# A change to a kernel

A Trainium2 kernel in raw Bass. Each change is traced through the code before it is run; then its result is given, and at the end why.

## The inputs

From the reference program:

~~~python
D_MODEL = 1024
BATCH = 1
SEQ = 256
DEPTH = 1
DEC_BATCH = 8
DEC_SEQ = 1
PAST_LEN = 2048
PAGE_SIZE = 128
SSD_HEADS = 16
SSD_HEADDIM = 64
SSD_D = SSD_HEADS * SSD_HEADDIM
SSD_GROUPS = 2
D_STATE = 128
CONV_W = 4
CONV_DIM = SSD_D + 2 * SSD_GROUPS * D_STATE
SSD_CHUNK = 64
HG_HEADS = 8
HG_DK = 128
HG_DV = 128
HG_D = HG_HEADS * HG_DV
HG_CHUNK = 32
D_MIX = SSD_D + HG_D
IN_SPLITS = (SSD_D, CONV_DIM, SSD_HEADS, HG_HEADS * HG_DK, HG_HEADS * HG_DK, HG_D, HG_D)
IN_COLS = sum(IN_SPLITS)
N_EGROUPS = 4
EXPERTS_PER_GROUP = 4
N_EXPERTS = N_EGROUPS * EXPERTS_PER_GROUP
EXPERT_FF = 512
TOP_K = 2
PLE_DIM = 256
EPS = 1e-6
kernel_name = 'hybrid_ssd_hgrn2_hmoe_decode_step'
~~~

The reference program's inputs, by name, type and shape:

~~~text
x_prompt: float32 [1, 256, 1024]
x_sample: float32 [8, 1, 1024]
state_ssm: float32 [1, 8, 16, 64, 128]
state_conv: float32 [1, 8, 3, 1536]
state_hgrn: float32 [1, 8, 8, 128, 128]
p_prompt: float32 [1, 1, 256, 256]
p_sample: float32 [1, 8, 1, 256]
norm_mix_w: float32 [1, 1024]
w_in: float32 [1, 1024, 6672]
conv_w: float32 [1, 4, 1536]
conv_b: float32 [1, 1536]
dt_bias: float32 [1, 16]
a_log: float32 [1, 16]
d_skip: float32 [1, 16]
ssd_norm_w: float32 [1, 1024]
lb_logits: float32 [2, 1024]
hg_norm_w: float32 [1, 1024]
w_out: float32 [1, 2048, 1024]
norm_ffn_w: float32 [1, 1024]
w_router_group: float32 [1, 1024, 4]
b_router_group: float32 [1, 4]
w_router_expert: float32 [1, 1024, 16]
b_router_expert: float32 [1, 4, 4]
w_exp_gate: float32 [1, 16, 1024, 512]
w_exp_up: float32 [1, 16, 1024, 512]
w_exp_down: float32 [1, 16, 512, 1024]
norm_ple_w: float32 [1, 1024]
w_ple_gate: float32 [1, 1024, 1024]
w_ple_proj: float32 [1, 256, 1024]
final_norm_w: float32 [1024]
~~~

## The kernel

This version passes the check below. Parts that the changes do not touch are left out, as marked.

~~~python
from contextlib import ExitStack
import concourse.bass as bass
import numpy as np
from concourse import mybir
ALU = mybir.AluOpType
ACT = mybir.ActivationFunctionType
AX = mybir.AxisListType
F32 = mybir.dt.float32
P = 128
D = 1024
NP_, NS = 256, 8
T = NP_ + NS
KT = D // P
H, HD, N = 16, 64, 128
G = 2
SD = H * HD
CONV = SD + 2 * G * N
# ... lines 18 to 26 stand in the diff
P_X, P_Q, P_F, P_V, P_G, P_Z = 0, 12, 20, 28, 36, 44
# ... lines 28 to 34 stand in the diff
    i = np.arange(P)
    row, col = i[:, None], i[None, :]
    c = np.zeros((P, K_N), np.float32)
    c[:, K_ID:K_ID + P] = row == col
    c[:, K_CAUSAL:K_CAUSAL + P] = row <= col
    c[:, K_ONES:K_ONES + P] = 1.0
    c[:, K_ONES + P:K_ONES + 2 * P] = row <= col
    c[:, K_AFTER:K_AFTER + P] = row > col
    for a in range(LEVELS):
        x = row ^ col
# ... lines 45 to 50 stand in the diff
        self.at = {}
    def add(self, *name):
# ... lines 53 to 60 stand in the diff
        a.add("xT", ft)
    v.add("prm")
    v.add("prmD")
# ... lines 64 to 68 left out
    for tt in range(2):
        for half in range(2):
# ... lines 71 to 85 left out
    for tt in range(2):
        for half in range(2):
            a.add("vtok", tt, half)
    for half in range(2):
        a.add("vs", half)
    for h in range(HH):
        for tt in range(2):
# ... lines 93 to 98 left out
    v.add("os")
# ... lines 100 to 102 left out
        v.add("on", h)
    for c in range(KT):
# ... lines 105 to 121 stand in the diff
    for i in range(2):
        a.add("pT", i)
# ... lines 124 to 127 left out
    for tt in range(3):
        for half in range(2):
            a.add("out", tt, half)
    return a, v
def build(nc, ins, outs, consts):
    ja, jv = make_jobs()
    ds = bass.ds
    def dram(name, shape):
# ... lines 136 to 141 stand in the diff
    w_pp = ins["w_ple_proj"][0].rearrange("(k p) c -> p k c", p=P)
    ctx = ExitStack()
    with ctx:
        def sb(name, shape):
            return ctx.enter_context(nc.sbuf_tensor(name, shape, F32))
        def sem(name):
            return ctx.enter_context(nc.semaphore(name))
        K = sb("K", [P, K_N])
        ident = K[:, K_ID:K_ID + P]
        ones = K[:, K_ONES:K_ONES + P]
        xT = sb("xT", [P, KT, T])
        hT = sb("hT", [P, KT, T])
        sq = sb("sq", [P, KT, T])
        prm = sb("prm", [P, R_N + 8])
        rstd = sb("rstd", [P, 2, T])
        arena = sb("arena", [P, ARENA])
        used = [0]
        def carve(*shape, at=None):
            if at is not None:
                used[0] = at
            n = int(np.prod(shape))
            v = arena[:, used[0]:used[0] + n]
            used[0] += n
            assert used[0] <= ARENA, used[0]
            if len(shape) == 1:
                return v
            names = "abcd"[:len(shape)]
            return v.rearrange(f"p ({' '.join(names)}) -> p {' '.join(names)}",
# ... lines 170 to 179 stand in the diff
        CBm = carve(G, 384)
        AM = carve(2, H, P)
# ... lines 182 to 198 left out
        KL = carve(2, NP_)
# ... lines 200 to 202 left out
        stage_h = carve(HH, DV)
        S2 = carve(2, HH, DV)
# ... lines 205 to 222 stand in the diff
        def small(*shape):
            n = int(np.prod(shape))
            v = smalls[:, sm[0]:sm[0] + n]
            sm[0] += n
            assert sm[0] <= 900
# ... lines 228 to 252 left out
        lbe = small(3, HH)
        dpair = small(2)
# ... lines 255 to 263 stand in the diff
        a_full, a_took = sem("a_full"), sem("a_took")
        v_full, v_took = sem("v_full"), sem("v_took")
        ld_k = sem("ld_k")
        ld_x = sem("ld_x")
        ld_p = sem("ld_p")
        ld_s = sem("ld_s")
# ... lines 270 to 276 stand in the diff
        sp = sem("softplus")
        dt_ready = sem("dt_ready")
# ... lines 279 to 285 left out
        xds_ready = sem("xds_ready")
        u1_ready, u1_used = sem("u1_ready"), sem("u1_used")
# ... lines 288 to 293 stand in the diff
        vs_out, vb_in = sem("vs_out"), [sem("vb_in0"), sem("vb_in1")]
        s2_in = [sem("s2_in0"), sem("s2_in1")]
        s2_new, s2_out = sem("s2_new"), [sem("s2_out0"), sem("s2_out1")]
        s2_pe = sem("s2_pe")
        u2_ready = sem("u2_ready")
# ... lines 299 to 308 stand in the diff
        @block.sync
        def _(eng):
            eng.dma_start(K[:, :], consts).then_inc(ld_k, 16)
            for i, (t0, n) in enumerate(TOK):
                src = ins["x_prompt"][0, t0:t0 + n] if i < 2 else ins["x_sample"][:, 0]
                eng.dma_start(xtok[0:n, i], src).then_inc(ld_x, 16)
            def w_group(slot, group, col, after):
                if after is not None:
                    eng.wait_ge(a_full, after)
                eng.dma_start(W[:, slot].rearrange("p (k c) -> p k c", k=KT),
                              w_in[:, :, col]).then_inc(w_slot[slot], 16)
# ... lines 320 to 326 left out
            for g in range(2):
                w_group((11 + g) % 2, None, slice(C_Z + 512 * g, C_Z + 512 * g + 512),
                        PROJ0 + 4 * (10 + g))
            for g in range(4):
                if g < 2:
                    eng.wait_ge(a_full, PROJ0 + 4 * (12 + g))
                else:
# ... lines 334 to 359 stand in the diff
                eng.dma_start(dst, ostage[0:n, tt]).then_inc(o_store, 16)
            eng.wait_ge(o_store, 48)
        @block.gpsimd
        def _(eng):
            for r, name, rows in ((R_CW, "conv_w", 48), (R_CB, "conv_b", 12), (R_SN, "ssd_norm_w", 8),
# ... lines 365 to 369 left out
                eng.dma_start(prow[r:r + rows], src).then_inc(ld_p, 16)
            eng.dma_start(prow[R_FIN:R_FIN + 8], ins["final_norm_w"].rearrange("(c p) -> c p", p=P)).then_inc(ld_p, 16)
            eng.dma_start(prow[R_LB:R_LB + 16], ins["lb_logits"].rearrange("r (c p) -> (r c) p", p=P)).then_inc(ld_p, 16)
            eng.dma_start(dpair[0:KT], ins["d_skip"][0].rearrange("(f h) -> f h", h=2)).then_inc(ld_p, 16)
            eng.dma_start(crow[0:24], ins["state_conv"][0].rearrange("b k c -> (b k) c")).then_inc(ld_p, 16)
            eng.dma_start(wdt, w_in[:, :, C_DT:C_DT + H]).then_inc(ld_s, 16)
            eng.dma_start(dtb, ins["dt_bias"][0:1].to_broadcast([P, H])).then_inc(ld_s, 16)
            eng.dma_start(alog, ins["a_log"][0:1].to_broadcast([P, H])).then_inc(ld_s, 16)
            eng.dma_start(wr[:, :, 0:4], ins["w_router_group"][0].rearrange("(k p) c -> p k c", p=P)).then_inc(ld_r, 16)
            eng.dma_start(wr[:, :, 4:20], ins["w_router_expert"][0].rearrange("(k p) c -> p k c", p=P)).then_inc(ld_r, 16)
            eng.dma_start(rb[:, 0:4], ins["b_router_group"][0:1].to_broadcast([P, 4])).then_inc(ld_r, 16)
            eng.dma_start(rb[:, 4:20], ins["b_router_expert"][0:1].rearrange("o g e -> o (g e)").to_broadcast([P, E])
                          ).then_inc(ld_r, 16)
            eng.dma_start(outs[6][0, :, 0:2], ins["state_conv"][0, :, 1:3]).then_inc(store, 16)
            n_store = 1
            eng.wait_ge(v_took, jv["bcs"] + 1)
# ... lines 386 to 414 left out
            eng.wait_ge(a_took, ja["vs", 1] + 1)
# ... lines 416 to 420 left out
            eng.wait_ge(v_took, jv["y", KT - 1] + 1)
            for b in range(NS):
# ... lines 423 to 427 left out
                eng.dma_start(vb[:, s], v_rows[b:b + 1].to_broadcast([P, HH * DV])).then_inc(vb_in[s], 16)
                eng.dma_start(S2[:, s], ins["state_hgrn"][0, b].rearrange("h k v -> k h v")).then_inc(s2_in[s], 16)
# ... lines 430 to 436 left out
            eng.wait_ge(a_took, ja["sth", HH - 1] + 1)
            eng.dma_start(outs[4][0, 0].rearrange("h k v -> k h v"), stage_h).then_inc(store, 16)
            n_store += 1
# ... lines 440 to 445 stand in the diff
            def bank_a(n):
                if not isinstance(n, int) or n >= 4:
                    eng.wait_ge(a_took, n - 3)
            def open_a(*name):
                n = ja[name]
                bank_a(n)
                return bank[n % 4]
            def open_v(*name):
                n = jv[name]
                if n >= 4:
                    eng.wait_ge(v_took, n - 3)
                return bank[4 + n % 4]
            def norm(k):
# ... lines 459 to 462 left out
                last.then_inc(v_full, 1)
            eng.wait_ge(ld_k, 16)
            eng.wait_ge(ld_x, 48)
            for ft in range(KT):
# ... lines 467 to 469 left out
                last.then_inc(a_full, 1)
# ... lines 471 to 630 left out
            for g in range(G):
# ... lines 632 to 635 left out
                last.then_inc(v_full, 1)
            for h in range(HH):
                ps = open_v("on", h)
                eng.wait_ge(sq_m, 2)
                mm(ps[:, 0:T], ones, sq16[:, h], start=True, stop=True).then_inc(v_full, 1)
            eng.wait_ge(mixed, 16)
            for c in range(KT):
# ... lines 643 to 651 left out
                last.then_inc(v_full, 1)
# ... lines 653 to 655 left out
            ps = open_v("rt")
            for i, (t0, n) in enumerate(TOK):
# ... lines 658 to 713 stand in the diff
                    last = nc.tensor.transpose(ps[:, t0:t0 + n], ptok[0:n, i, c * P:(c + 1) * P], ident[0:n, 0:n])
# ... lines 715 to 722 stand in the diff
                    last = mm(ps[:, 0:T], w[:, k, (c % 4) * P:(c % 4 + 1) * P], hT[:, k], start=(k == 0), stop=(k == KT - 1))
                last.then_inc(a_full, 1)
                ps = open_v("pp", c)
                eng.wait_ge(a_took, ja["pT", 1] + 1)
                for k in range(2):
                    last = mm(ps[:, 0:T], wpp[:, k, c * P:(c + 1) * P], pT[:, k], start=(k == 0), stop=(k == 1))
                last.then_inc(v_full, 1)
            norm(3)
            eng.wait_ge(norm_done, 4 * KT)
            for i, (t0, n) in enumerate(TOK):
                for half in range(2):
# ... lines 734 to 736 left out
                    last.then_inc(a_full, 1)
        @block.scalar
        def _(eng):
            activation = nc.scalar.activation
            def full(*name):
                n = ja[name]
                eng.wait_ge(a_full, n + 1)
                return bank[n % 4]
            def norm(k):
                eng.wait_ge(norm_in[k][0], norm_in[k][1])
                activation(sq[:, :, :], xT[:, :, :], ACT.Square).then_inc(sq_done, 1)
# ... lines 748 to 808 left out
            def hg_head(h):
                hl = h % 2
                activation(PR[:, P_F + h, 0:NP_], full("o", h)[:, 0:NP_], ACT.Copy).then_inc(a_took, 1)
                activation(klt[:, hl].rearrange("p a b -> p (a b)"), full("klt", h)[:, 0:NP_], ACT.Copy).then_inc(a_took, 1)
                activation(stage_h[:, h], full("sth", h)[:, 0:DV], ACT.Copy).then_inc(a_took, 1)
# ... lines 814 to 816 left out
            for b in range(NS):
                eng.wait_ge(vb_in[b % 2], 16 * (b // 2 + 1))
                for h in range(HH):
# ... lines 820 to 822 left out
                    activation(U2[:, u % 2], vb[:, b % 2, h * DV:(h + 1) * DV], ACT.Copy,
                               scale=KK[:, h, NP_ + b:NP_ + b + 1]).then_inc(u2_ready, 1)
            zg = [PR[:, P_Z:P_Z + 8], PR[:, P_G:P_G + 8]]
            for z in zg:
                activation(z, z, ACT.Silu).then_inc(gate_silu, 1)
            eng.wait_ge(y_raw, 1)
            activation(sq16, PR[:, 0:8], ACT.Square).then_inc(sq_m, 1)
            eng.wait_ge(v_took, jv["yn", 1] + 1)
            activation(ms8[:, 2:4], ms8[:, 0:2], ACT.Sqrt).then_inc(sd_m, 1)
            eng.wait_ge(v_took, jv["os"] + 1)
            activation(sq16, PR[:, P_F:P_F + 8], ACT.Square).then_inc(sq_m, 1)
# ... lines 834 to 858 stand in the diff
            for c in range(KT):
                if c >= 2:
                    eng.wait_ge(v_took, jv["pp", c - 2] + 1)
                activation(gs[:, c % 2], full("pg", c)[:, 0:T], ACT.Sigmoid).then_inc(a_took, 1)
            norm(3)
            for i, (t0, n) in enumerate(TOK):
                for half in range(2):
                    activation(ostage[0:n, i, 512 * half:512 * half + 512], full("out", i, half)[0:n, :],
# ... lines 867 to 877 stand in the diff
                return bank[4 + n % 4]
            def took(*name):
                eng.wait_ge(v_took, jv[name] + 1)
            def tt(out, a, b, op=ALU.mult):
                return nc.vector.tensor_tensor(out, a, b, op)
            def ts(out, a, s1, op0, s2=None, op1=None):
                if op1 is None:
                    return nc.vector.tensor_scalar(out, a, s1, None, op0)
                return nc.vector.tensor_scalar(out, a, s1, s2, op0, op1)
            def stt(out, a, s, b, op0, op1):
                return nc.vector.scalar_tensor_tensor(out, a, s, b, op0, op1)
            def col(r):
                return prm[:, r:r + 1]
            def spread(x, n):
                rows = x.shape[0]
                return x.rearrange("p (h o) -> p h o", o=1).to_broadcast([rows, x.shape[1], n])
            def norm(k, row):
                ps = full("norm", k)
                ts(rstd[:, 0], ps[:, 0:T], 1.0 / D, ALU.mult, EPS, ALU.add).then_inc(v_took, 1)
                eng.wait_ge(sd_done, k + 1)
                link(nc.vector.reciprocal(rstd[:, 0], rstd[:, 1]))
                for ft in range(KT):
                    stt(hT[:, ft], xT[:, ft], col(row + ft), rstd[:, 0], ALU.mult, ALU.mult).then_inc(norm_done, 1)
# ... lines 901 to 1066 left out
            for g in range(G):
                ts(ms8[:, g], full("yn", g)[:, 0:T], 1.0 / (SD // G), ALU.mult, EPS, ALU.add).then_inc(v_took, 1)
            eng.wait_ge(sd_m, 1)
            link(nc.vector.reciprocal(ms8[:, 2:4], ms8[:, 2:4]))
            for f in range(KT):
                stt(y[:, f], y[:, f], col(R_SN + f), ms8[:, 2 + f // 4], ALU.mult, ALU.mult).then_inc(mixed, 1)
            eng.wait_ge(mixed, KT)
            for h in range(HH):
                ts(ms8[:, h], full("on", h)[:, 0:T], 1.0 / DV, ALU.mult, EPS, ALU.add).then_inc(v_took, 1)
# ... lines 1076 to 1078 left out
            for h in range(HH):
                stt(o[:, h], o[:, h], col(R_HN + h), ms8[:, h], ALU.mult, ALU.mult).then_inc(mixed, 1)
            for c in range(KT):
                tt(xT[:, c], xT[:, c], full("mix", c)[:, 0:T], ALU.add).then_inc(v_took, 1)
            norm(1, R_FFN)
            def bc(x, n=4):
                return x.rearrange("p (t o) -> p t o", o=1).to_broadcast([P, 3, n])
            def red(out, x, op):
                link(nc.vector.tensor_reduce(out, x, AX.X, op))
            def first_max(out, x, tmp, m):
                red(m, x, ALU.max)
                link(tt(tmp, x, bc(m), ALU.is_equal))
                link(tt(tmp, tmp, w4))
                red(m, tmp, ALU.max)
# ... lines 1093 to 1099 stand in the diff
            took("rt")
            lg = rt[:, :, 0:4]
            red(r1[:, 0], lg, ALU.max)
            tt(rs[:, 0], lg, bc(r1[:, 0]), ALU.subtract).then_inc(r_in, 1)
            link(tt(rs[:, 3], lg, rb[:, 0:4].rearrange("p (o e) -> p o e", o=1).to_broadcast([P, 3, 4]), ALU.add))
# ... lines 1105 to 1113 left out
            ohb = ohg.rearrange("p t (g o) -> p t g o", o=1).to_broadcast([P, 3, EG, EPG])
# ... lines 1115 to 1119 left out
            tt(rs[:, 8], rs[:, 7], bc(r1[:, 6]), ALU.subtract).then_inc(r_in, 1)
# ... lines 1121 to 1128 left out
            link(tt(rs[:, 10], rs[:, 9], bc(r1[:, 0])))
            link(tt(rs[:, 10], rs[:, 10], rs[:, 16]))
            red(r1[:, 1], rs[:, 10], ALU.add)
            link(nc.vector.reciprocal(r1[:, 2], r1[:, 1]))
# ... lines 1133 to 1157 stand in the diff
            for c in range(KT):
                ps = full("pp", c)
                eng.wait_ge(a_took, ja["pg", c] + 1)
                link(tt(gs[:, c % 2], gs[:, c % 2], ps[:, 0:T]))
# ... lines 1162 to 1169 left out
def kernel(**inputs):
# ... lines 1171 to 1173 left out
    arrays, ins = {}, {}
    for name in _INS:
        x = np.ascontiguousarray(inputs[name])
        arrays[f"in_{name}"] = x
        ins[name] = nc.dram_tensor(f"in_{name}", x.shape, mybir.dt.from_np(x.dtype), kind="ExternalInput").ap()
# ... lines 1179 to 1184 left out
~~~

## The check

Each version is built for the chip and then run in the instruction-level simulator with its race detector on. The run must end, and the outputs must be finite and agree with the reference within bounds. A version can fail by a data race, a semaphore race, a deadlock, NaN or inf, wrong values, a read of memory that it has not written, or a refusal by the build. The simulator fills memory that was never written with NaN and refuses most reads of bytes that still belong to an earlier tile.

## Change 1, to the kernel above

~~~diff
--- before.py
+++ after.py
@@ -18,9 +18,11 @@
 CT = CONV // P
 HH, DK, DV = 8, 128, 128
 E, EG, EPG, FF = 16, 4, 4, 512
+TOP_K = 2
+FAR = 1e6
 PLE = 256
 EPS = 1e-6
-ARENA = 43500
+ARENA = 43400
 TOK = [(0, 128), (128, 128), (256, 8)]
 BIG = 1e30
 C_Z, C_X, C_DT, C_Q = 0, SD, SD + CONV, SD + CONV + H
@@ -28,7 +30,9 @@
 NPROJ = 52
 LEVELS = 7
 K_ID, K_CAUSAL, K_ONES, K_AFTER, K_LM, K_W4 = 0, 128, 256, 512, 640, 640 + 1024
-K_N = K_W4 + 4
+K_IOTA = K_W4 + 4
+K_TOK = K_IOTA + 384
+K_N = K_TOK + 3
 R_CW, R_CB, R_SN, R_HN, R_MIX, R_FFN, R_PLE, R_FIN, R_LB = 0, 48, 60, 68, 76, 84, 92, 100, 108
 R_N = 124
 def constants():
@@ -45,6 +49,8 @@
         c[:, K_LM + a * P:K_LM + (a + 1) * P] = (x >= 2 ** a) & (x < 2 ** (a + 1)) & (row < col)
     c[:, K_LM + LEVELS * P:K_LM + (LEVELS + 1) * P] = row == col
     c[:, K_W4:K_W4 + 4] = [4, 3, 2, 1]
+    c[:, K_IOTA:K_IOTA + 3 * P] = np.arange(1, 3 * P + 1)
+    c[:, K_TOK:K_TOK + 3] = row + P * np.arange(3)
     return c
 class JobList:
     def __init__(self):
@@ -53,8 +59,13 @@
         self.at[name] = len(self.at)
     def __getitem__(self, name):
         return self.at[name if isinstance(name, tuple) else (name,)]
-def n0(name):
-    return slice(name[1] % 4, name[1] % 4 + 1)
+class ExpertSems:
+    def __init__(self, sem, k):
+        for name in ("g", "u", "x", "t", "d"):
+            setattr(self, name + "_full", sem(f"{k}_{name}_full"))
+            setattr(self, name + "_took", sem(f"{k}_{name}_took"))
+        for name in ("wg", "wu", "wd", "rows", "sent"):
+            setattr(self, name, [sem(f"{k}_{name}{i}") for i in range(2)])
 def make_jobs():
     a, v = JobList(), JobList()
     for ft in range(KT):
@@ -105,17 +116,11 @@
         v.add("mix", c)
     v.add("norm", 1)
     v.add("rt")
-    while len(v.at) % 4:
-        v.add("skip", len(v.at))
-    while len(a.at) % 4:
-        a.add("skip", len(a.at))
-    for e in range(E):
-        for b in range(3):
-            a.add("gate", e, b)
-            a.add("actT", e, b)
-            v.add("up", e, b)
-            v.add("down", e, b, 0)
-            v.add("down", e, b, 1)
+    for tt in range(3):
+        for half in range(2):
+            a.add("ht", tt, half)
+    v.add("cnt")
+    v.add("tab")
     for ft in range(KT):
         v.add("yt", ft)
     v.add("norm", 2)
@@ -136,6 +141,8 @@
         return nc.dram_tensor(name, shape, F32, kind="Internal").ap()
     bc_rows = dram("bc_rows", (NS, 2 * G * N))
     v_rows = dram("v_rows", (NS, HH * DV))
+    h_rows = dram("h_rows", (T, D))
+    pair_rows = dram("pair_rows", (TOP_K * T, D))
     w_in = ins["w_in"][0].rearrange("(k p) c -> p k c", p=P)
     w_out = ins["w_out"][0].rearrange("(k p) c -> p k c", p=P)
     w_pg = ins["w_ple_gate"][0].rearrange("(k p) c -> p k c", p=P)
@@ -170,10 +177,12 @@
                                **{c: s for c, s in zip(names, shape)})
         PR = carve(NPROJ, T)
         W = carve(2, 4096)
+        smalls = carve(900)
+        early = used[0]
         CV = carve(CT, T)
         vtok = carve(2, D)
-        smalls = carve(900)
         temp = used[0]
+        slot0 = early + 2 * KT * T
         xdt = carve(2, D)
         xw = carve(2, D)
         btok = carve(2, G * N)
@@ -205,18 +214,31 @@
         vb = carve(2, HH * DV)
         U2 = carve(2, DV)
         junk = rstd[:, 0, 0:N]
-        sq16 = carve(KT, T, at=temp)
+        KK = sq
+        sq16 = carve(KT, T, at=early)
         ms8 = carve(KT, T)
-        KK = sq
-        EW = carve(2, 3, 4096, at=0)
-        acc = carve(3, D)
+        assert used[0] <= slot0
+        htok = carve(3, D, at=early)
+        EW = [carve(3, 4096, at=slot0), carve(3, 4096, at=0)]
+        xg = carve(2, D)
+        xgT = carve(2, KT, P)
         sil = carve(2, FF)
         act = carve(2, FF)
         actT = carve(2, 4, P)
-        WP = carve(2, 4096, at=0)
+        ys = carve(2, D)
+        assert used[0] <= early
+        OH = carve(2, 3, P, at=slot0 + 12288)
+        rv = carve(3, E, 4)
+        tabf = carve(3 * E, 4)
+        Mt = carve(3, E)
+        slot1 = carve(3, E)
+        pairs = carve(3, 2, D, at=0)
+        acc = carve(3, D)
+        WP = carve(2, 4096, at=slot0)
+        wpp = carve(2, D)
         ptok = carve(3, PLE)
-        pT = carve(2, T)
-        wpp = carve(2, D)
+        assert used[0] <= slot0 + 12288
+        pT = carve(2, T, at=12288)
         gs = carve(2, T)
         ostage = carve(3, D)
         sm = [0]
@@ -255,9 +277,12 @@
         wr = sb("wr", [P, KT, 20])
         rb = sb("rb", [P, 20])
         rt = sb("rt", [P, 3, 20])
-        rs = sb("rs", [P, 24, 3, 4])
+        rs = sb("rs", [P, 18, 3, 4])
         gates = sb("gates", [P, 3, E])
         r1 = sb("r1", [P, 8, 3])
+        chips = sb("chips", [P, 2])
+        row_of = ctx.enter_context(nc.sbuf_tensor("rows", [P, 2, 3 * E], mybir.dt.uint32))
+        most = ctx.enter_context(nc.sbuf_tensor("most", [P, 1], mybir.dt.int32))
         dtx = sq[0:NS, 0:4, :].rearrange("p a b -> p (a b)")[:, 0:D]
         eax = sq[0:NS, 4:8, :].rearrange("p a b -> p (a b)")[:, 0:D]
         bank = [ctx.enter_context(nc.psum_tensor(f"bank{i}", [P, 512], F32)) for i in range(8)]
@@ -270,7 +295,7 @@
         ld_r = sem("ld_r")
         w_slot = [sem("w_slot0"), sem("w_slot1")]
         sq_done, sd_done, norm_done = sem("sq_done"), sem("sd_done"), sem("norm_done")
-        dve = sem("dve")
+        dve, o_dve = sem("dve"), sem("o_dve")
         ea_ready = sem("ea_ready")
         conv_done = sem("conv_done")
         silu_done = sem("silu_done")
@@ -288,6 +313,7 @@
         store = sem("store")
         hg_sig, hg_fk = sem("hg_sig"), sem("hg_fk")
         drow_ready = sem("drow_ready")
+        mixers_done = sem("mixers_done")
         lb_exp, lb_in = sem("lb_exp"), sem("lb_in")
         qk_ready, kl_ready = sem("qk_ready"), sem("kl_ready")
         at_ready = sem("at_ready")
@@ -299,10 +325,14 @@
         y_raw, gate_silu, sq_m, sd_m, mixed = (sem("y_raw"), sem("gate_silu"), sem("sq_m"), sem("sd_m"),
                                                sem("mixed"))
         r_in, r_exp = sem("r_in"), sem("r_exp")
-        e_slot = [sem("e_slot0"), sem("e_slot1")]
-        acc_clear = sem("acc_clear")
+        hrow_out = sem("hrow_out")
+        mt_ready, oh_ready, oh_used, tab_ready = sem("mt_ready"), sem("oh_ready"), sem("oh_used"), sem("tab_ready")
+        xg_clear = sem("xg_clear")
+        pair_in, acc_ready = sem("pair_in"), sem("acc_ready")
+        main, over = ExpertSems(sem, "m"), ExpertSems(sem, "o")
+        o_tab, o_tab_took, o_oh_ready, o_oh_used = sem("o_tab"), sem("o_tab_took"), sem("o_oh_ready"), sem("o_oh_used")
+        wp_again = sem("wp_again")
         ld_pp = sem("ld_pp")
-        wp_slot = [sem("wp_slot0"), sem("wp_slot1")]
         o_store = sem("o_store")
         block = ctx.enter_context(nc.Block())
         PROJ0 = ja["proj", 0]
@@ -334,26 +364,57 @@
                     eng.wait_ge(v_full, jv["mix", 2 * (g - 2) + 1] + 1)
                 eng.dma_start(W[:, (13 + g) % 2].rearrange("p (k c) -> p k c", k=16),
                               w_out[:, :, 256 * g:256 * g + 256]).then_inc(w_slot[(13 + g) % 2], 16)
-            eng.wait_ge(v_took, jv["mix", KT - 1] + 1)
-            with eng.Fori(0, 4) as it:
-                for j in range(4):
-                    s = j % 2
-                    ex = it * 4 + j
-                    eng.wait_ge(v_full, it * 36 + (jv["up", 0, 0] + 9 * (j - 1) if j else jv["up", 0, 0] - 9))
-                    for m, name in enumerate(("w_exp_gate", "w_exp_up")):
-                        eng.dma_start(EW[:, s, m].rearrange("p (k c) -> p k c", k=KT),
-                                      ins[name][0, ds(ex, 1)].rearrange("e (k p) c -> p (e k) c", p=P)
-                                      ).then_inc(e_slot[s], 16)
-                    eng.dma_start(EW[:, s, 2].rearrange("p (k c) -> p k c", k=4),
-                                  ins["w_exp_down"][0, ds(ex, 1)].rearrange("e (k p) c -> p (e k) c", p=P)
-                                  ).then_inc(e_slot[s], 16)
-            eng.wait_ge(v_took, jv["down", E - 1, 2, 1] + 1)
-            eng.dma_start(ptok[:, 0:2], ins["p_prompt"][0, 0].rearrange("(t p) c -> p t c", p=P)).then_inc(ld_pp, 16)
-            eng.dma_start(ptok[0:NS, 2], ins["p_sample"][0, :, 0]).then_inc(ld_pp, 16)
-            eng.dma_start(wpp[:, :], w_pp).then_inc(ld_pp, 16)
-            for g in range(2):
-                eng.dma_start(WP[:, g].rearrange("p (k c) -> p k c", k=KT),
-                              w_pg[:, :, 512 * g:512 * g + 512]).then_inc(wp_slot[g], 16)
+            def weights(m, t, ex, h, p, first):
+                for k, (name, slot, full, used_by) in enumerate((
+                        ("w_exp_gate", m.wg, m.g_full, t - 1), ("w_exp_up", m.wu, m.u_full, t - 1),
+                        ("w_exp_down", m.wd, m.d_full, t * 2 - 2))):
+                    if not first:
+                        eng.wait_ge(full, used_by)
+                    eng.dma_start(EW[p][:, k].rearrange("p (k c) -> p k c", k=KT if k < 2 else 4),
+                                  ins[name][0, ds(ex, 1)].rearrange("e (k p) c -> p (e k) c", p=P)
+                                  ).then_inc(slot[p], 16)
+            def ple_weights(done):
+                eng.dma_start(ptok[:, 0:2], ins["p_prompt"][0, 0].rearrange("(t p) c -> p t c", p=P)).then_inc(done, 16)
+                eng.dma_start(ptok[0:NS, 2], ins["p_sample"][0, :, 0]).then_inc(done, 16)
+                eng.dma_start(wpp[:, :], w_pp).then_inc(done, 16)
+                for g in range(2):
+                    eng.dma_start(WP[:, g].rearrange("p (k c) -> p k c", k=KT),
+                                  w_pg[:, :, 512 * g:512 * g + 512]).then_inc(done, 16)
+            eng.wait_ge(v_full, jv["os"] + 1)
+            eng.wait_ge(a_took, ja["sth", HH - 1] + 1)
+            eng.wait_ge(mixers_done, 1)
+            weights(main, 0, 0, 0, 0, True)
+            eng.wait_ge(v_full, jv["mix", KT - 1] + 1)
+            weights(main, 1, 1, 0, 1, True)
+            with eng.Fori(1, E // 2) as it:
+                for p in range(2):
+                    weights(main, it * 2 + p, it * 2 + p, it, p, False)
+            eng.wait_ge(main.d_full, 2 * (E - 1))
+            ple_weights(ld_pp)
+            eng.wait_ge(tab_ready, 1)
+            crowded = eng.value_load(most[0:1, 0:1], min_val=0, max_val=T)
+            with eng.If(crowded > P):
+                eng.wait_ge(main.d_full, 2 * E)
+                eng.wait_ge(ld_pp, 80)
+                for t in range(2):
+                    weights(over, t, t, 0, t, True)
+                with eng.Fori(1, E // 2) as it:
+                    for p in range(2):
+                        weights(over, it * 2 + p, it * 2 + p, it, p, False)
+                with eng.Fori(E // 2, E) as it:
+                    for p in range(2):
+                        weights(over, it * 2 + p, it * 2 + (p - E), it, p, False)
+                eng.wait_ge(over.d_full, 4 * E)
+                ple_weights(wp_again)
+                for p in range(2):
+                    eng.wait_ge(over.sent[p], 16 * E)
+            eng.wait_ge(main.d_full, 2 * E)
+            for p in range(2):
+                eng.wait_ge(main.sent[p], 16 * (E // 2))
+            for k in range(TOP_K):
+                r = pair_rows[k * T:(k + 1) * T]
+                eng.dma_start(pairs[:, 0:2, k], r[0:NP_].rearrange("(t p) d -> p t d", p=P)).then_inc(pair_in, 16)
+                eng.dma_start(pairs[0:NS, 2, k], r[NP_:T]).then_inc(pair_in, 16)
             for tt, (t0, n) in enumerate(TOK):
                 eng.wait_ge(a_took, ja["out", tt, 1] + 1)
                 dst = outs[0][0, t0:t0 + n] if tt < 2 else outs[1][:, 0]
@@ -440,6 +501,46 @@
             eng.wait_ge(store, 16 * n_store)
             eng.wait_ge(s2_out[0], 16 * 4)
             eng.wait_ge(s2_out[1], 16 * 4)
+            eng.memset(chips[:, 0:1], 0.0).then_inc(mixers_done, 1)
+            eng.wait_ge(v_full, jv["mix", KT - 1] + 1)
+            for p in range(2):
+                eng.memset(xg[:, p], 0.0).then_inc(xg_clear, 1)
+            def gather(m, t, base):
+                p = t % 2
+                if t >= 2:
+                    eng.wait_ge(m.x_full, 2 * (t - 2) + 2)
+                eng.indirect_dma_start(
+                    out=xg[:, p], out_offset=None, in_=h_rows,
+                    in_offset=bass.IndirectOffsetOnAxis(ap=row_of[:, 0, base + t:base + t + 1], axis=0),
+                    bounds_check=T - 1, oob_is_err=False).then_inc(m.rows[p], 16)
+            def scatter(m, t, base):
+                p = t % 2
+                eng.wait_ge(m.d_took, 2 * (t + 1))
+                eng.indirect_dma_start(
+                    out=pair_rows, out_offset=bass.IndirectOffsetOnAxis(ap=row_of[:, 1, base + t:base + t + 1], axis=0),
+                    in_=ys[:, p], in_offset=None,
+                    bounds_check=TOP_K * T - 1, oob_is_err=False).then_inc(m.sent[p], 16)
+            def tokens(m, n, base):
+                for t in range(2):
+                    gather(m, t, base)
+                for t in range(n):
+                    if t + 2 < n:
+                        gather(m, t + 2, base)
+                    scatter(m, t, base)
+            eng.wait_ge(tab_ready, 1)
+            eng.wait_ge(hrow_out, 48)
+            eng.wait_ge(xg_clear, 2)
+            tokens(main, E, 0)
+            crowded = eng.value_load(most[0:1, 0:1], min_val=0, max_val=T)
+            with eng.If(crowded > P):
+                eng.wait_ge(o_tab_took, 1)
+                for p in range(2):
+                    eng.wait_ge(main.sent[p], 16 * (E // 2))
+                tokens(over, 2 * E, E)
+                for p in range(2):
+                    eng.wait_ge(over.sent[p], 16 * E)
+            for p in range(2):
+                eng.wait_ge(main.sent[p], 16 * (E // 2))
         @block.tensor
         def _(eng):
             mm = nc.tensor.matmul
@@ -658,56 +759,121 @@
                 for k in range(KT):
                     last = mm(ps[0:n, 20 * i:20 * i + 20], hT[:, k, t0:t0 + n], wr[:, k], start=(k == 0), stop=(k == KT - 1))
             last.then_inc(v_full, 1)
-            for name in jv.at:
-                if name[0] == "skip":
-                    mm(open_v(*name)[:, 0:1], ident, ones[:, 0:1], start=True, stop=True).then_inc(v_full, 1)
-            for name in ja.at:
-                if name[0] == "skip":
-                    mm(open_a(*name)[:, 0:1], ident, ones[:, 0:1], start=True, stop=True).then_inc(a_full, 1)
-            A0, V0 = ja["gate", 0, 0], jv["up", 0, 0]
-            assert A0 % 4 == 0 and V0 % 4 == 0
-            with eng.Fori(0, 4) as it:
-                for j in range(4):
-                    s = j % 2
-                    wg = EW[:, s, 0].rearrange("p (k c) -> p k c", k=KT)
-                    wu = EW[:, s, 1].rearrange("p (k c) -> p k c", k=KT)
-                    wd = EW[:, s, 2].rearrange("p (k c) -> p k c", k=4)
-                    eng.wait_ge(e_slot[s], it * 96 + 48 * (j // 2 + 1))
-                    for b, (t0, n) in enumerate(TOK):
-                        u = 3 * j + b
-                        na, nv = 2 * u, 3 * u
-                        eng.wait_ge(a_took, it * 24 + (A0 + na - 3))
-                        ps = bank[na % 4]
-                        for k in range(KT):
-                            last = mm(ps[0:n, :], hT[:, k, t0:t0 + n], wg[:, k], start=(k == 0), stop=(k == KT - 1))
-                        last.then_inc(a_full, 1)
-                        eng.wait_ge(v_took, it * 36 + (V0 + nv - 3))
-                        ps = bank[4 + nv % 4]
-                        for k in range(KT):
-                            last = mm(ps[0:n, :], hT[:, k, t0:t0 + n], wu[:, k], start=(k == 0), stop=(k == KT - 1))
-                        last.then_inc(v_full, 1)
-                        eng.wait_ge(a_took, it * 24 + (A0 + na - 2))
-                        eng.wait_ge(v_took, it * 36 + (V0 + nv + 1))
-                        ps = bank[(na + 1) % 4]
-                        for k in range(4):
-                            last = nc.tensor.transpose(ps[:, k * P:(k + 1) * P], act[:, u % 2, k * P:(k + 1) * P], ident)
-                        last.then_inc(a_full, 1)
-                        eng.wait_ge(a_took, it * 24 + (A0 + na + 2))
-                        for half in range(2):
-                            eng.wait_ge(v_took, it * 36 + (V0 + nv + 1 + half - 3))
-                            ps = bank[4 + (nv + 1 + half) % 4]
-                            for k in range(4):
-                                last = mm(ps[0:n, :], actT[:, u % 2, k, 0:n], wd[:, k, 512 * half:512 * half + 512],
-                                          start=(k == 0), stop=(k == 3))
-                            last.then_inc(v_full, 1)
+            for i, (t0, n) in enumerate(TOK):
+                for half in range(2):
+                    ps = open_a("ht", i, half)
+                    for j in range(4):
+                        last = nc.tensor.transpose(ps[0:n, j * P:(j + 1) * P], hT[:, 4 * half + j, t0:t0 + n], ident)
+                    last.then_inc(a_full, 1)
+            eng.wait_ge(mt_ready, 3)
+            ps = open_v("cnt")
+            for i in range(4):
+                c = slice(E * i, E * i + E)
+                for k in range(min(i + 1, 3)):
+                    last = mm(ps[:, c], ones if k < i else K[:, K_CAUSAL:K_CAUSAL + P], Mt[:, k],
+                              start=(k == 0), stop=(k == min(i, 2)))
+            last.then_inc(v_full, 1)
+            def table(ps, turns, ready, used_, done):
+                for t in range(turns):
+                    eng.wait_ge(ready, t + 1)
+                    for i in range(3):
+                        last = mm(ps[:, 4 * t:4 * t + 4], OH[:, t % 2, i], rv[:, i, t % E], start=(i == 0), stop=(i == 2))
+                    last.then_inc(used_ if t < turns - 1 else done, 1)
+            table(open_v("tab"), E, oh_ready, oh_used, v_full)
+            def gate(m, t, h, p, wait=True):
+                wg = EW[p][:, 0].rearrange("p (k c) -> p k c", k=KT)
+                eng.wait_ge(m.x_took, t * 2 + 2)
+                if wait:
+                    eng.wait_ge(m.t_took, t - 1)
+                eng.wait_ge(m.wg[p], h * 16 + 16)
+                for k in range(KT):
+                    last = mm(bank[p][:, :], xgT[:, p, k], wg[:, k], start=(k == 0), stop=(k == KT - 1))
+                last.then_inc(m.g_full, 1)
+            def turn_rows(m, t, h, p):
+                eng.wait_ge(m.rows[p], h * 16 + 16)
+                for half in range(2):
+                    for j in range(4):
+                        c = slice((4 * half + j) * P, (4 * half + j + 1) * P)
+                        last = nc.tensor.transpose(bank[2 + half][:, j * P:(j + 1) * P], xg[:, p, c], ident)
+                    last.then_inc(m.x_full, 1)
+            def up(m, t, h, p, wait=True):
+                wu = EW[p][:, 1].rearrange("p (k c) -> p k c", k=KT)
+                if wait:
+                    eng.wait_ge(m.u_took, t - 1)
+                eng.wait_ge(m.wu[p], h * 16 + 16)
+                for k in range(KT):
+                    last = mm(bank[4 + p][:, :], xgT[:, p, k], wu[:, k], start=(k == 0), stop=(k == KT - 1))
+                last.then_inc(m.u_full, 1)
+            def down(m, t, h, p, wait=True):
+                wd = EW[p][:, 2].rearrange("p (k c) -> p k c", k=4)
+                eng.wait_ge(m.t_took, t + 1)
+                eng.wait_ge(m.wd[p], h * 16 + 16)
+                for half in range(2):
+                    if wait:
+                        eng.wait_ge(m.d_took, t * 2 - 1 + half)
+                    for k in range(4):
+                        last = mm(bank[6 + half][:, :], actT[:, p, k], wd[:, k, 512 * half:512 * half + 512],
+                                  start=(k == 0), stop=(k == 3))
+                    last.then_inc(m.d_full, 1)
+            def turn_act(m, t, h, p):
+                eng.wait_ge(m.u_took, t + 1)
+                for k in range(4):
+                    last = nc.tensor.transpose(bank[p][:, k * P:(k + 1) * P], act[:, p, k * P:(k + 1) * P], ident)
+                last.then_inc(m.t_full, 1)
+            def experts(m, n):
+                turn_rows(m, 0, 0, 0)
+                gate(m, 0, 0, 0, wait=False)
+                turn_rows(m, 1, 0, 1)
+                up(m, 0, 0, 0, wait=False)
+                turn_act(m, 0, 0, 0)
+                gate(m, 1, 0, 1, wait=False)
+                turn_rows(m, 2, 1, 0)
+                up(m, 1, 0, 1, wait=False)
+                down(m, 0, 0, 0, wait=False)
+                turn_act(m, 1, 0, 1)
+                with eng.Fori(1, n // 2 - 1) as it:
+                    t = it * 2
+                    gate(m, t, it, 0)
+                    turn_rows(m, t + 1, it, 1)
+                    up(m, t, it, 0)
+                    down(m, t - 1, it - 1, 1)
+                    turn_act(m, t, it, 0)
+                    gate(m, t + 1, it, 1)
+                    turn_rows(m, t + 2, it + 1, 0)
+                    up(m, t + 1, it, 1)
+                    down(m, t, it, 0)
+                    turn_act(m, t + 1, it, 1)
+                t, h = n - 2, n // 2 - 1
+                gate(m, t, h, 0)
+                turn_rows(m, t + 1, h, 1)
+                up(m, t, h, 0)
+                down(m, t - 1, h - 1, 1)
+                turn_act(m, t, h, 0)
+                gate(m, t + 1, h, 1)
+                up(m, t + 1, h, 1)
+                down(m, t, h, 0)
+                turn_act(m, t + 1, h, 1)
+                down(m, t + 1, h, 1)
+                eng.wait_ge(m.d_took, 2 * n)
+                eng.wait_ge(m.t_took, n)
+            eng.wait_ge(a_took, ja["ht", 2, 1] + 1)
+            eng.wait_ge(v_took, jv["tab"] + 1)
+            experts(main, E)
+            eng.wait_ge(tab_ready, 1)
+            crowded = eng.value_load(most[0:1, 0:1], min_val=0, max_val=T)
+            with eng.If(crowded > P):
+                table(bank[4], 2 * E, o_oh_ready, o_oh_used, o_tab)
+                eng.wait_ge(o_tab_took, 1)
+                experts(over, 2 * E)
+                eng.wait_ge(wp_again, 80)
             for ft in range(KT):
                 ps = open_v("yt", ft)
-                eng.wait_ge(v_took, jv["down", E - 1, 2, 1] + 1)
+                eng.wait_ge(acc_ready, 3)
                 for i, (t0, n) in enumerate(TOK):
                     last = nc.tensor.transpose(ps[:, t0:t0 + n], acc[0:n, i, ft * P:(ft + 1) * P], ident[0:n, 0:n])
                 last.then_inc(v_full, 1)
             norm(2)
-            eng.wait_ge(ld_pp, 48)
+            eng.wait_ge(ld_pp, 80)
             for c in range(2):
                 ps = open_a("pT", c)
                 for i, (t0, n) in enumerate(TOK):
@@ -715,8 +881,6 @@
                 last.then_inc(a_full, 1)
             eng.wait_ge(norm_done, 3 * KT)
             for c in range(KT):
-                if c % 4 == 0:
-                    eng.wait_ge(wp_slot[c // 4], 16)
                 w = WP[:, c // 4].rearrange("p (k c) -> p k c", k=KT)
                 ps = open_a("pg", c)
                 for k in range(KT):
@@ -834,25 +998,52 @@
             eng.wait_ge(v_took, jv["on", HH - 1] + 1)
             activation(ms8[:, :], ms8[:, :], ACT.Sqrt).then_inc(sd_m, 1)
             norm(1)
+            def turned_rows(m, t, p):
+                for half in range(2):
+                    eng.wait_ge(m.x_full, t * 2 + (half + 1))
+                    activation(xgT[:, p, 4 * half:4 * half + 4].rearrange("p k c -> p (k c)"), bank[2 + half][:, :],
+                               ACT.Copy).then_inc(m.x_took, 1)
+            def silu(m, t, p, wait=True):
+                eng.wait_ge(m.g_full, t + 1)
+                if wait:
+                    eng.wait_ge(m.u_took, t - 1)
+                activation(sil[:, p], bank[p][:, :], ACT.Silu).then_inc(m.g_took, 1)
+            def turned_act(m, t, p):
+                eng.wait_ge(m.t_full, t + 1)
+                activation(actT[:, p].rearrange("p k c -> p (k c)"), bank[p][:, :], ACT.Copy).then_inc(m.t_took, 1)
+            def experts(m, n):
+                turned_rows(m, 0, 0)
+                for t in range(2):
+                    silu(m, t, t, wait=False)
+                    turned_rows(m, t + 1, 1 - t)
+                    turned_act(m, t, t)
+                with eng.Fori(1, n // 2 - 1) as it:
+                    for p in range(2):
+                        t = it * 2 + p
+                        silu(m, t, p)
+                        turned_rows(m, t + 1, 1 - p)
+                        turned_act(m, t, p)
+                silu(m, n - 2, 0)
+                turned_rows(m, n - 1, 1)
+                turned_act(m, n - 2, 0)
+                silu(m, n - 1, 1)
+                turned_act(m, n - 1, 1)
+            for i, (t0, n) in enumerate(TOK):
+                for half in range(2):
+                    activation(htok[0:n, i, 512 * half:512 * half + 512], full("ht", i, half)[0:n, :],
+                               ACT.Copy).then_inc(a_took, 1)
+                eng.wait_ge(a_took, ja["ht", i, 1] + 1)
+                eng.dma_start(h_rows[t0:t0 + n], htok[0:n, i]).then_inc(hrow_out, 16)
             eng.wait_ge(r_in, 1)
             activation(rs[:, 1], rs[:, 0], ACT.Exp).then_inc(r_exp, 1)
             eng.wait_ge(r_in, 2)
             activation(rs[:, 9], rs[:, 8], ACT.Exp).then_inc(r_exp, 1)
-            for name in ja.at:
-                if name[0] == "skip":
-                    activation(rstd[:, 1, n0(name)], full(*name)[:, 0:1], ACT.Copy).then_inc(a_took, 1)
-            A0, V0 = ja["gate", 0, 0], jv["up", 0, 0]
-            with eng.Fori(0, 4) as it:
-                for j in range(4):
-                    for b, (t0, n) in enumerate(TOK):
-                        u = 3 * j + b
-                        na = 2 * u
-                        eng.wait_ge(a_full, it * 24 + (A0 + na + 1))
-                        eng.wait_ge(v_took, it * 36 + (V0 + 3 * u - 5))
-                        activation(sil[0:n, u % 2], bank[na % 4][0:n, :], ACT.Silu).then_inc(a_took, 1)
-                        eng.wait_ge(a_full, it * 24 + (A0 + na + 2))
-                        activation(actT[:, u % 2, :, 0:n], bank[(na + 1) % 4][:, :].rearrange("p (k c) -> p k c", k=4)[:, :, 0:n],
-                                   ACT.Copy).then_inc(a_took, 1)
+            experts(main, E)
+            eng.wait_ge(tab_ready, 1)
+            crowded = eng.value_load(most[0:1, 0:1], min_val=0, max_val=T)
+            with eng.If(crowded > P):
+                experts(over, 2 * E)
+            eng.wait_ge(hrow_out, 48)
             norm(2)
             for c in range(2):
                 activation(pT[:, c], full("pT", c)[:, 0:T], ACT.Copy).then_inc(a_took, 1)
@@ -867,11 +1058,11 @@
                                ACT.Copy).then_inc(a_took, 1)
         @block.vector
         def _(eng):
-            own = [0]
-            def link(ins_):
-                own[0] += 1
-                ins_.then_inc(dve, 1)
-                eng.wait_ge(dve, own[0])
+            own = {dve: 0, o_dve: 0}
+            def link(ins_, chain=dve):
+                own[chain] += 1
+                ins_.then_inc(chain, 1)
+                eng.wait_ge(chain, own[chain])
             def full(*name):
                 n = jv[name]
                 eng.wait_ge(v_full, n + 1)
@@ -1093,7 +1284,9 @@
                 link(tt(out, tmp, bc(m), ALU.is_equal))
             w4 = K[:, K_W4:K_W4 + 4].rearrange("p (o e) -> p o e", o=1).to_broadcast([P, 3, 4])
             link(nc.vector.memset(rt[:, :, :], 0.0))
-            link(nc.vector.memset(acc[:, :, :], 0.0))
+            eng.wait_ge(mixers_done, 1)
+            for i in range(3):
+                link(nc.vector.memset(Mt[:, i], 0.0))
             ps = full("rt")
             link(nc.vector.tensor_copy(rt[:, 0:2], ps[:, 0:40].rearrange("p (t c) -> p t c", c=20)))
             nc.vector.tensor_copy(rt[0:NS, 2], ps[0:NS, 40:60]).then_inc(v_took, 1)
@@ -1133,25 +1326,82 @@
             link(tt(r1[:, 2], r1[:, 2], r1[:, 5]))
             link(tt(rs[:, 10], rs[:, 10], bc(r1[:, 2])))
             link(tt(g4, ohb, rs[:, 10].rearrange("p t (o e) -> p t o e", o=1).to_broadcast([P, 3, EG, EPG])))
-            for name in jv.at:
-                if name[0] == "skip":
-                    nc.vector.tensor_copy(rstd[:, 0, n0(name)], full(*name)[:, 0:1]).then_inc(v_took, 1)
-            A0, V0 = ja["gate", 0, 0], jv["up", 0, 0]
-            with eng.Fori(0, 4) as it:
-                for j in range(4):
-                    ex = it * 4 + j
-                    for b, (t0, n) in enumerate(TOK):
-                        u = 3 * j + b
-                        na, nv = 2 * u, 3 * u
-                        eng.wait_ge(v_full, it * 36 + (V0 + nv + 1))
-                        eng.wait_ge(a_took, it * 24 + (A0 + na + 1))
-                        stt(act[0:n, u % 2], sil[0:n, u % 2], gates[0:n, b, ds(ex, 1)], bank[4 + nv % 4][0:n, :],
-                            ALU.mult, ALU.mult).then_inc(v_took, 1)
-                        for half in range(2):
-                            eng.wait_ge(v_full, it * 36 + (V0 + nv + half + 2))
-                            c = acc[0:n, b, 512 * half:512 * half + 512]
-                            tt(c, c, bank[4 + (nv + half + 1) % 4][0:n, :], ALU.add).then_inc(v_took, 1)
-            took("down", E - 1, 2, 1)
+            chosen = rs[:, 16].rearrange("p t (o e) -> p t o e", o=1).to_broadcast([P, 3, EG, EPG])
+            for i, (t0, n) in enumerate(TOK):
+                tt(Mt[0:n, i].rearrange("p (g e) -> p g e", g=EG), ohb[0:n, i], chosen[0:n, i]).then_inc(mt_ready, 1)
+            tokid = K[:, K_TOK:K_TOK + 3]
+            nc.vector.tensor_copy(rv[:, :, :, 0], spread(tokid, E))
+            link(nc.vector.tensor_copy(rv[:, :, :, 1], gates[:, :, :]))
+            nc.vector.memset(rv[:, :, :, 3], 1.0)
+            link(stt(rs[:, 17], rs[:, 15], float(T), bc(tokid), ALU.mult, ALU.add))
+            link(nc.vector.tensor_copy(rv[:, :, :, 2].rearrange("p t (g e) -> p t g e", g=EG),
+                                       rs[:, 17].rearrange("p t (o e) -> p t o e", o=1).to_broadcast([P, 3, EG, EPG])))
+            ps = full("cnt")
+            eng.wait_ge(mt_ready, 3)
+            tt(slot1[:, :, :], ps[:, 0:3 * E].rearrange("p (t e) -> p t e", e=E), Mt[:, :, :])
+            nc.vector.tensor_reduce(most[:, :], ps[:, 3 * E:4 * E], AX.X, ALU.max).then_inc(v_took, 1)
+            took("cnt")
+            def one_hots(turns, first, ready, used_):
+                for t in range(turns):
+                    c = (first + t) // E
+                    if t >= 2:
+                        eng.wait_ge(used_, t - 1)
+                    tt(OH[:, t % 2], K[:, K_IOTA + P * c:K_IOTA + P * c + P].rearrange("p (o s) -> p o s", o=1)
+                       .to_broadcast([P, 3, P]),
+                       slot1[:, :, t % E:t % E + 1].to_broadcast([P, 3, P]), ALU.is_equal).then_inc(ready, 1)
+            def tables(ps, turns, first):
+                return nc.vector.tensor_copy(tabf[:, first:first + turns].rearrange("p t c -> p (t c)"),
+                                             ps[:, 0:4 * turns])
+            def row_numbers(turns, first, chain):
+                f = tabf[:, first:first + turns]
+                link(ts(f[:, :, 3], f[:, :, 3], -FAR, ALU.mult, FAR, ALU.add), chain)
+                link(tt(row_of[:, 0, first:first + turns], f[:, :, 0], f[:, :, 3], ALU.add), chain)
+                return tt(row_of[:, 1, first:first + turns], f[:, :, 2], f[:, :, 3], ALU.add)
+            one_hots(E, 0, oh_ready, oh_used)
+            tables(full("tab"), E, 0).then_inc(v_took, 1)
+            took("tab")
+            row_numbers(E, 0, dve).then_inc(tab_ready, 1)
+            eng.wait_ge(tab_ready, 1)
+            def mul(m, t, p, base):
+                eng.wait_ge(m.u_full, t + 1)
+                eng.wait_ge(m.g_took, t + 1)
+                stt(act[:, p], sil[:, p], tabf[:, ds(t + base, 1), 1], bank[4 + p][:, :], ALU.mult, ALU.mult
+                    ).then_inc(m.u_took, 1)
+            def result(m, t, h, p, wait=True):
+                for half in range(2):
+                    eng.wait_ge(m.d_full, t * 2 + (1 + half))
+                    if wait and not half:
+                        eng.wait_ge(m.sent[p], h * 16)
+                    nc.vector.tensor_copy(ys[:, p, 512 * half:512 * half + 512], bank[6 + half][:, :]).then_inc(m.d_took, 1)
+            def experts(m, n, base):
+                mul(m, 0, 0, base)
+                mul(m, 1, 1, base)
+                result(m, 0, 0, 0, wait=False)
+                mul(m, 2, 0, base)
+                result(m, 1, 0, 1, wait=False)
+                mul(m, 3, 1, base)
+                result(m, 2, 1, 0)
+                with eng.Fori(2, n // 2) as it:
+                    t = it * 2
+                    mul(m, t, 0, base)
+                    result(m, t - 1, it - 1, 1)
+                    mul(m, t + 1, 1, base)
+                    result(m, t, it, 0)
+                result(m, n - 1, n // 2 - 1, 1)
+            experts(main, E, 0)
+            crowded = eng.value_load(most[0:1, 0:1], min_val=0, max_val=T)
+            with eng.If(crowded > P):
+                one_hots(2 * E, E, o_oh_ready, o_oh_used)
+                eng.wait_ge(o_tab, 1)
+                link(tables(bank[4], 2 * E, E), o_dve)
+                row_numbers(2 * E, E, o_dve).then_inc(o_tab_took, 1)
+                eng.wait_ge(o_tab_took, 1)
+                for p in range(2):
+                    eng.wait_ge(main.sent[p], 16 * (E // 2))
+                experts(over, 2 * E, E)
+            eng.wait_ge(pair_in, 64)
+            for i, (t0, n) in enumerate(TOK):
+                tt(acc[0:n, i], pairs[0:n, i, 0], pairs[0:n, i, 1], ALU.add).then_inc(acc_ready, 1)
             for ft in range(KT):
                 tt(xT[:, ft], xT[:, ft], full("yt", ft)[:, 0:T], ALU.add).then_inc(v_took, 1)
             norm(2, R_PLE)
~~~

### Trace

1. Hunks in order.
- Constants: `TOP_K`, `FAR`, `ARENA` 43500→43400, K grows by 387 columns (iota, token ids).
- `ExpertSems` replaces `n0`; jobs `skip/gate/actT/up/down` give way to `ht`, `cnt`, `tab`.
- DRAM `h_rows`, `pair_rows`.
- Arena: `smalls` moves ahead of `CV`; `sq16/ms8/htok` at `early`; `EW` at `slot0` and 0; new `xg,xgT,ys,OH,rv,tabf,Mt,slot1,pairs`.
- SBUF: `rs` 24→18, `chips`, `rows`, `most`.
- Semaphores: `mixers_done`, `hrow_out`, tables, `main`, `over`, `pair_in`, `ld_pp` 80.
- Sync: expert weights and pair loads. GpSimd: gathers and scatters. TensorE, ScalarE and VectorE: the new expert pipeline, plus a conditional overflow pass.

2. Arena offsets in floats. PR 13728, W to 21920, smalls to 22820 = `early`, CV to 25988, vtok to 28036 = `temp` (same as before). `slot0` = 22820+4224 = 27044. `sq16` 22820–24932, `ms8` to 27044: the assert holds with equality. EW[0] 27044–39332, EW[1] 0–12288, xg to 14336, xgT 16384, sil 17408, act 18432, actT 19456, ys 21504 ≤ 22820. OH 39332–40100, rv 40292, tabf 40484, Mt 40532, slot1 40580. WP to 35236, wpp 37284, ptok 38052 ≤ 39332. pT 12288 to ostage 16416. Some mixer carves are left out, so the 43400 peak there is not visible.

3. SBUF total. Words: K 2055, xT/hT/sq 6336, prm 132, rstd 528, arena 43400, wr 160, rb 20, rt 60, rs 216, gates 48, r1 24, chips 2, rows 96, most 1: 53078, or 212312 bytes. The Trainium skill gives about 208 KiB usable. Left: about 500 bytes; rounding each tensor to 32 bytes adds about 110. The printed tensors fit; an allocation in a left-out line cannot be excluded.

4. Do `sq16/ms8` overwrite live CV or vtok? `sq16` is written after `eng.wait_ge(y_raw, 1)`, `ms8` after `full("yn", g)`, which TensorE issues after the mixer matmuls. The y_raw producer is left out; nothing printed contradicts it. htok needs `full("ht",...)`, behind `mixed` 16, so the sq16 and ms8 readers have finished.

5. Is EW[0] loaded over live mixer data? Sync waits `os`, `sth` and `mixers_done`; GpSimd raises the last only after `store` and `s2_out` drain and after its wait on `y`. EW[1] and xg cover PR and W; both wait for `mix` KT-1 on v_full, hence for every matmul reading y, o and W. VectorE waits `mixers_done` before touching Mt, then OH, rv, slot1. These close.

6. Routing tables. `cnt` group i sums ones over earlier tiles and `row <= col` for its own: an inclusive rank; i = 3 gives totals. Groups in the bank run one after another, and `start` clears bits and not data, as the Trainium skill says of `first_mm`, so finished columns stay readable. Mt rows 8–127 of tile 2 stay zero by the memset. `slot1` is rank or 0, and iota starts at 1, so 0 matches nothing. `rv` columns 0–3 are all written over 128 partitions before `oh_ready`; gates of the empty rows come from the zeroed `rt`. OH reuse: turn 2 waits `oh_used` 1, turn 15 waits 14; TensorE gives 15 such increments, and the sixteenth turn increments `v_full`. Empty slots get 1e6 and are dropped by `bounds_check`; full slots get exact integers up to 527. The meaning of `rs[:, 15]` is in left-out lines.

7. Do gathers leave unwritten xg? `memset(xg[:, p])` precedes, with `xg_clear` 2 waited. h_rows waits `hrow_out` 48.

8. TensorE banks, t = 0, 1, 2, 15. Gate uses bank p, turn_act the same bank after `u_took` t+1, and `mul` waits `g_took` t+1, so silu has read it. Gate(2) waits `t_took` 1: turned_act(0) done. Up(2) in bank 4 waits `u_took` 1. Down(1) waits `d_took` 1 then 2; down(15) 29 and 30. turn_rows(t+1) has no own wait on banks 2 and 3, but gate(t) ahead of it waits `x_took` 2t+2. First use is covered by `ja["ht",2,1]+1` and `jv["tab"]+1`.

9. SBUF rings. xgT[0] for t=2 is written after `x_full` from turn_rows(2), behind up(0) on TensorE, whose matmuls complete in order. act[p] reuse: `u_full` t+1 follows turn_act(t-2). actT: `t_full` t+1 follows down(t-2). sil: `u_took` t-1. xg: gather(2) waits `x_full` 2. ys: result(2) waits `sent[0]` 16, result(15) waits `sent[1]` 112, seven earlier odd scatters. Each has one DMA in flight per semaphore, as `rows`, `wg`, `wu`, `wd` do.

10. Deadlock? turn_rows(2) precedes down(0), and GpSimd issues gather(2) before scatter(0). turn_rows(3) needs gather(3), behind scatter(0), which needs `d_took` 2; VectorE does result(0) before mul(2). mul(1) precedes result(0), and up(1) precedes down(0). Loop bounds: TensorE it 1..6 covers t 2–13, then 14 and 15 by hand; VectorE it 2..7 covers mul 4–15 and result 3–14, then 15. All counts meet.

11. Weights: t waits `g_full` and `u_full` t-1, `d_full` 2t-2, so expert t-2 has left the slot. `ple_weights` waits `d_full` 30: down(14), the last user of EW[0]. pairs and acc over EW[1] follow `d_full` 32 and `sent` 128 each. TensorE waits `ld_pp` 80, five DMAs, replacing the removed `wp_slot` waits. `pair_in` 64 is four DMAs. Each token has two distinct pair rows, so pair_rows is fully written.

12. Are two scatters in flight to `pair_rows` a race? scatter(t+1) waits only `d_took`. The addressed rows are disjoint. Whether the detector compares actual rows or the whole tensor is not shown, so this remains a risk.

13. Overflow branch: 528 pairs over 16 experts average 33, so `crowded > P` is unlikely. If taken, OH reuse follows `tab`, bank 4 waits on `o_tab`, and `row_of` columns 16–47 are separate.

14. Operands: row indices uint32, `most` int32 by max from PSUM, one PSUM input per VectorE instruction, no GpSimd access to PSUM. `tabf[:, ds(...), 1]` is a per-partition scalar.

15. Weighing: no printed fault survives. The riskiest new access is EW[0] loaded early over the mixer temporaries; `eng.wait_ge(mixers_done, 1)` with `os` and `sth` closes it. Residual risk lies in left-out carves, the `rs` rows, the SBUF margin and the detector's view of scatters. The forecast is a pass.

Verdict before the run: it passes the check (chance of passing: 73 in 100).

### Result

The version passed the check.

## Why change 1 passed

A near version failed with a data race:

~~~text
RaceCondition: Single-core race (core 0)
WRITE(arena) without proper synchronization with prior op READ(arena) that updates s2_out1 to 64, but this WRITE only waited on s2_out1 >= 48. The prior op is SDMA packets on SWDGE queue 0 (qPoolDynamic) engines 0,1,2,3,4,5,6,7,8,9,10,11,12,13,14,15 (#71 on engine 0).
Prior Instruction I-419 :  PL DMACopy wait:S[s2_new]>=64 out=[dt.float32@out_7_set+917504:[[128, 128], [16384, 8], [1, 128]]] in=[dt.float32@arena_set+39044:[[43400, 128], [128, 8], [1, 128]]] queue=qPoolDynamic mode=Copy oob_is_err=True cce_op=AluOpType.bypass single_packet=False ant_dge_precooked=False  update:S[s2_out1]+=16
[cut]
~~~

From that version to this one (the hunks that bear on the fault; 4 others are left out):

~~~diff
--- before.py
+++ after.py
@@ -1285,4 +1285,5 @@
             w4 = K[:, K_W4:K_W4 + 4].rearrange("p (o e) -> p o e", o=1).to_broadcast([P, 3, 4])
             link(nc.vector.memset(rt[:, :, :], 0.0))
+            eng.wait_ge(mixers_done, 1)
             for i in range(3):
                 link(nc.vector.memset(Mt[:, i], 0.0))
~~~

The easiest place to break is the reuse of the recurrent-state staging area by the routing tables. The message's store reads `arena` from 39044, 8×128 floats, so up to 40068. Its output offset 917504 is 7×131072, the last sample's state, and it raises `s2_out1` to 64. `OH` is carved at `slot0 + 12288` = 39332 and ends at 40100, so it overlaps that source.

In this version VectorE executes `eng.wait_ge(mixers_done, 1)` ahead of the `Mt` memsets and so ahead of every `OH` write. GpSimd raises `mixers_done` only after `eng.wait_ge(s2_out[1], 16 * 4)`. The full count means the DMA has finished reading.

The near version lacks that VectorE wait, and its WRITE had waited only for `s2_out1 >= 48`, three of four stores. The message, as far as it is printed, does not name the writer. `OH` by VectorE is likely: the weight load into `EW[0]`, which also reaches 39332, has its own `mixers_done` wait in this version, while `Mt` starts at 40484, outside the range read. The rule comes from the message, and the Trainium skill agrees: the completed increment, once waited for, orders a DMA against later work.

On a chip. No chip run of this version is shown, and a pass in the simulator leaves that open.

The trace in hindsight. The forecast was right. Step 5 decided it: "VectorE waits `mixers_done` before touching Mt, then OH, rv, slot1". Step 15 instead ranks the `EW[0]` load as riskiest; the near run points more to the VectorE side of the same signal. The pass settles the doubts of steps 3 and 12 for this run: space sufficed, and the detector accepted scatters to disjoint rows. Steps 4 and 6 rest on left-out lines (the `y_raw` producer, `rs[:, 15]`), step 2 on unseen carves. Step 13 leaves one thing unexamined: VectorE's conditional branch counts its links on `o_dve`, so skipping it leaves the `dve` count true. Which way the branch went is not shown.

To carry over. When a change carves new buffers over a region that a DMA still stores from, check each engine that writes there for its own wait reaching the last store's full count; a wait on another engine covers only what that engine orders.
